# A change to a kernel

A Trainium2 kernel in raw Bass. Each change is traced through the code before it is run; then its result is given, and at the end why.

## The inputs

From the reference program:

~~~python
D_MODEL = 1024
BATCH = 1
SEQ = 512
DEPTH = 1
PLE_DIM = 256
MLA_HEADS = 4
QK_NOPE_DIM = 128
QK_ROPE_DIM = 64
QK_HEAD_DIM = QK_NOPE_DIM + QK_ROPE_DIM
V_HEAD_DIM = 128
Q_LORA_RANK = 256
KV_LORA_RANK = 128
ROPE_THETA = 10000.0
MLA_WIDTH = MLA_HEADS * V_HEAD_DIM
Q_BLOCK = 128
MLSTM_HEADS = 4
MLSTM_HEAD_DIM = 128
MLSTM_WIDTH = MLSTM_HEADS * MLSTM_HEAD_DIM
CONV_WIDTH = 4
CHUNK = 64
D_MIX = MLA_WIDTH + MLSTM_WIDTH
IN_SIZES = (Q_LORA_RANK, KV_LORA_RANK, QK_ROPE_DIM, MLSTM_WIDTH, MLSTM_WIDTH, MLSTM_WIDTH, MLSTM_WIDTH, MLSTM_HEADS, MLSTM_HEADS)
D_IN = sum(IN_SIZES)
D_FF = ((8 * D_MODEL + 3 * 256 - 1) // (3 * 256)) * 256
EPS = 1e-6
DIFF_HEADS = 4
DIFF_HEAD_DIM = 64
DIFF_WIDTH = DIFF_HEADS * 2 * DIFF_HEAD_DIM
FOX_HEADS = 8
FOX_HEAD_DIM = 64
FOX_WIDTH = FOX_HEADS * FOX_HEAD_DIM
MIX_WIDTH = DIFF_WIDTH + FOX_WIDTH
IN_COLS = 3 * DIFF_WIDTH + 3 * FOX_WIDTH + FOX_HEADS
D_FF_2 = 4 * D_MODEL
N_BUCKETS = 32
MAX_DISTANCE = 128
NEG = -1e30
def setup_inputs(seed=0):
    out = dict(first_inputs(seed))
    for name, value in second_inputs(seed + 1).items():
        if name != "x":
            out[name + "_2"] = value
    return out
def setup_inputs(seed=0):
    import zlib
    import numpy as np
    out = dict(_drawn_inputs(seed))
    spreads = {}
    factors = {'q_norm': 4.841,
     'kv_norm': 2.756,
     'conv_b': 14.835,
     'gate_bias_i': 200.0,
     'b_f_2': 48.032,
     'lam_q1_2': 200.0,
     'lam_k1_2': 4.229,
     'lam_q2_2': 120.336,
     'lam_k2_2': 21.592,
     'subln_g_2': 2.743,
     'mlstm_norm': 5.226}
    for name, (base, spread) in spreads.items():
        noise = np.random.default_rng([zlib.crc32(name.encode()), seed]).standard_normal(out[name].shape)
        drawn = base * np.exp(spread * noise) if base else spread * noise
        out[name] = __import__('jax').numpy.asarray(drawn.astype(out[name].dtype))
    for name, factor in factors.items():
        out[name] = (out[name] * factor).astype(out[name].dtype)
    return out
~~~

## The kernel

This version passes the check below. Parts that the changes do not touch are left out, as marked.

~~~python
import math
from contextlib import ExitStack
import numpy as np
import concourse.bass as bass
from concourse import mybir
F32 = mybir.dt.float32
F32R = mybir.dt.float32r
I32 = mybir.dt.int32
ALU = mybir.AluOpType
ACT = mybir.ActivationFunctionType
AXIS_X = mybir.AxisListType.X
P = 128
S = 512
ST = S // P
D = 1024
KD = D // P
EPS = 1e-6
NEG = -1e30
Q_RANK, KV_RANK, ROPE, NOPE, MLA_V, MLA_H = 256, 128, 64, 128, 128, 4
ML_H, ML_D, ML_W, TAPS = 4, 128, 512, 4
FF1 = 2816
KF1 = FF1 // P
PLE = 256
C_KV, C_ROPE = Q_RANK, Q_RANK + KV_RANK
C_MQ = C_ROPE + ROPE
C_MK, C_MV, C_MO, C_MI = (C_MQ + n * ML_W for n in (1, 2, 3, 4))
C_MF = C_MI + ML_H
MLA_SCALE = float(np.float32((NOPE + ROPE) ** -0.5))
ML_SCALE = float(np.float32(ML_D ** -0.5))
GATE_F_ROW = 32
DF_H, DF_D, FX_H, FX_D = 4, 64, 8, 64
W2 = 512
FF2 = 4096
HALF2 = FF2 // P // 2
LAMBDA_INIT = 0.8 - 0.6 * math.exp(-0.3 * 0)
DF_SCALE = DF_D ** -0.5
FX_SCALE = FX_D ** -0.5
BUCKETS, MAX_DISTANCE = 32, 128
BIAS_W = 3 * P
DOWN = 2.0 ** -32
CLAMP = 2.0 ** 58
OVERFLOWS = 2.0 ** 28.5
SLAB = 8
PHASES = [("mv", 4), ("gates1", 1), ("mq", 4), ("mk", 4), ("mo0", 1), ("mo1", 1), ("mo2", 1), ("mo3", 1),
          ("cq0", 1), ("cq1", 1), ("ckv", 1), ("kpe", 1), ("uqpe", 1), ("ukv", 1),
          ("uq", 1), ("out1", KD), ("glu", 2 * KF1), ("down1", 3 * KD), ("proj", 2), ("ple", KD),
          ("dv", 4), ("dq0", 1), ("dk0", 1), ("dq1", 1), ("dk1", 1), ("dq2", 1), ("dk2", 1), ("dq3", 1), ("dk3", 1),
          ("fq0", 1), ("fk0", 1), ("fq1", 1), ("fk1", 1), ("gates2", 1), ("fv", 4),
          ("fq2", 1), ("fk2", 1), ("fq3", 1), ("fk3", 1), ("out2", KD),
          ("up_0", HALF2), ("down_0", 2 * KD), ("up_1", HALF2), ("down_1", 2 * KD)]
GROUP = 4
SLAB0, NSLABS = {}, 0
for _name, _n in PHASES:
    SLAB0[_name] = NSLABS
    NSLABS += _n
COLS, NCOLS = {}, 0
for _name, _n in [("attn_pre_norm", 8), ("attn_post_norm", 8), ("ffn_pre_norm", 8), ("ffn_post_norm", 8),
                  ("ln_attn_pre_2", 8), ("ln_attn_post_2", 8), ("ln_mlp_pre_2", 8), ("ln_mlp_post_2", 8),
                  ("q_norm", 2), ("kv_norm", 1), ("mlstm_norm", 4), ("subln", 1), ("conv_w", 32), ("conv_b", 8),
                  ("gate_bias", 2), ("b_f_2", 1), ("lam", 4), ("eps", 1), ("eps_down", 1), ("one", 1),
                  ("inv_freq", 1), ("sign", 1), ("half_pi", 1)]:
    COLS[_name] = NCOLS
    NCOLS += _n
NORMS = ([("attn_pre", KD, KD - 1)] + [(f"ml{h}", 1, 0) for h in range(ML_H - 1)] + [("cq", 2, 0), ("ckv", 1, 0), ("ml3", 1, 0)]
         + [("attn_post", KD, KD + 1), ("ffn_pre", KD, KD - 1), ("ffn_post", KD, KD + 1), ("pre_2", KD, KD - 1)]
         + [(f"df{h}", 1, 0) for h in range(DF_H)]
         + [("post_2", KD, KD + 1), ("mlp_pre_2", KD, KD - 1), ("mlp_post_2", KD, KD + 1)])
NORM_NO, SQ0, ADD0 = {}, {}, {}
_sq = _add = 0
for _n, (_name, _t, _a) in enumerate(NORMS):
    NORM_NO[_name], SQ0[_name], ADD0[_name] = _n, _sq, _add
    _sq += _t
    _add += _a
ADDS = {name: a for name, _, a in NORMS}
SPLITS = ([f"mv{t}" for t in range(ST)] + [f"mq{h}" for h in range(4)] + [f"mk{h}" for h in range(4)] + ["r"]
          + ["cq0", "cq1", "ckv", "kpe0", "kpe1", "qpe0", "qpe1"] + [f"v{t}" for t in range(ST)]
# ... lines 77 to 83 stand in the diff
PER_UNIT = {"ml": (2, 1), "mla": (1, 1), "df": (2, 2), "fx": (1, 1)}
FILLS = {"ml": {0: "mo2", 1: "mo3", 17: "cq0", 18: "cq1", 19: "ckv", 20: "kpe"},
         "mla": {0: "qn1", 2: "qn2", 4: "qn3"},
         "df": {0: "dk1", 1: "dq2", 2: "dk2", 3: "dq3", 4: "dk3", 5: "fq0", 6: "fk0", 8: "fq1", 9: "fk1"},
         "fx": {0: "fq2", 1: "fk2", 2: "fq3", 3: "fk3"}}
PROJECTED = ["dq0", "dk0", "dq1", "dk1", "dq2", "dk2", "dq3", "dk3", "fq0", "fk0", "fq1", "fk1", "fq2", "fk2", "fq3", "fk3"]
SCORE0, EXP0, UNIT0, HEAD0 = {}, {}, {}, {}
_s = _e = _u = _h = 0
for _name in ATTN:
    SCORE0[_name], EXP0[_name], UNIT0[_name], HEAD0[_name] = _s, _e, _u, _h
    _s += HEADS[_name] * ST * PER_UNIT[_name][0]
    _e += HEADS[_name] * ST * PER_UNIT[_name][1]
    _u += HEADS[_name] * ST
    _h += HEADS[_name]
NEXP = _e
LAG_EXP, LAG_NORM, LAG_T, LAG_LO, LAG_PV = 1, 2, 3, 4, 5
LAG_HEAD = LAG_PV + ST
LAG_TAIL = {"ml": LAG_PV + 1, "mla": LAG_PV + 1, "df": LAG_HEAD + 2, "fx": LAG_PV + 1}
PAIR_START, PAIR_COLS = (0, 3 * P), 11 * P
MIX_HI, MIX_LO, SET = 0, 8, 16
QH, QL, KH, KL, VH, VL, ROWS_HI, ROWS_LO, SEL, BIAS = (SET + n for n in (0, 4, 8, 12, 16, 20, 24, 25, 26, 24))
A_QPE_H, A_QPE_L, A_KH, A_KL, A_KPE_H, A_KPE_L, A_VH, A_VL = (SET + n for n in (8, 10, 12, 16, 20, 21, 22, 26))
ARENA = SET + 30
PROB, MO, TMP, SSUM, SQ, RSTD, NTILES = 0, 4, 8, 10, 11, 13, 14
RANK_SQ = (PROB + 3, SQ + 1, MO + 2)
POS, TURNS = MO, MO + 1
SIN, COS = POS, TURNS
PT_BANKS, STAT_BANK = (3, 4), 7
SCORE_BANKS = {"ml": (0, 1, 2, 6), "mla": (0, 1, 2), "df": (0, 1, 2, 6), "fx": (0, 1, 2)}
CTX_BANKS = {"ml": (5,), "mla": (5, 6), "df": (5,), "fx": (5, 6)}
def at(n, it, per):
    return it * per + n
def at_head(a, step, lag):
    h = (step - lag) // ST
    return h if step >= lag and (step - lag) % ST == 0 and h < HEADS[a] - (a == "ml") else None
def first_turn(it):
    return isinstance(it, int) and it == 0
def plan_psum(sem):
    uses, freed = {}, {}
    def use(key, bank, full, free, turns=1, step=0):
        uses[key] = (bank, freed.get(bank), full)
        freed[bank] = (free[0], free[1] + (turns - 1) * step)
    def slab(name, n=0):
        return (sem.slab_used, SLAB0[name] + n + 1)
    def split(name):
        return (sem.operand_lo, SPLIT_NO[name] + 1)
    def stat(name, used, value, bank_of=STAT_BANK):
        n = NORM_NO[name]
        use(("stat", name), bank_of, (sem.stat_ready, n + 1), (sem.root_done, n + 1))
        use(("spread", name), bank_of, (sem.spread_ready, n + 1), (used, value))
    def fill(key):
        if key[:2] == "qn":
            filled = slab("uq") if key == "qn3" else (sem.operand_filled, int(key[2]))
            use(key, STAT_BANK, filled, split(key))
        elif key[:2] == "mo":
            use(key, STAT_BANK, slab(key), (sem.gate_in, int(key[2]) + 1))
        else:
            use(key, STAT_BANK, slab(key), (sem.projected, PROJECTED.index(key) + 1))
    def attention(a, tail=None):
        per, _ = PER_UNIT[a]
        for step in range(HEADS[a] * ST + LAG_TAIL[a]):
            if tail and at_head(a, step, LAG_HEAD + 1) is not None:
                h = at_head(a, step, LAG_HEAD + 1)
                stat(f"{a}{h}", sem.head_normed, tail + h)
            if step in FILLS[a] and step < HEADS[a] * ST:
                fill(FILLS[a][step])
        for u in range(HEADS[a] * ST):
            for j in range(per):
                n = SCORE0[a] + per * u + j
# ... lines 153 to 215 left out
    for t in range(ST):
        use(f"fv{t}", t + 3, slab("fv", 3), split(f"fv{t}"))
# ... lines 218 to 236 left out
class Semaphores:
    def __init__(self, new):
        self.slab_hi = new("slab_hi")
        self.slab_lo = new("slab_lo")
# ... lines 241 to 270 left out
        self.operand_hi = new("operand_hi")
        self.operand_lo = new("operand_lo")
# ... lines 273 to 318 left out
        self.forget_cum = new("forget_cum")
# ... lines 320 to 327 left out
def build(nc, xT, pT_in, pos_in, cols_in, square_in, onehot_in, relb_in, stream, out):
    scratch = nc.dram_tensor("bias_rows", [DF_H, S], F32, kind="Internal").ap()
    with ExitStack() as ctx:
# ... lines 331 to 334 left out
        arena = sb("arena", [P, ARENA, S], F32R)
        tiles = sb("tiles", [P, NTILES, S], F32)
# ... lines 337 to 355 left out
        def t(n):
            return tiles[:, n]
        def ar(n):
            return arena[:, n]
        def col(name, n=0):
            return cols[:, COLS[name] + n:COLS[name] + n + 1]
        sem = Semaphores(lambda name: ctx.enter_context(nc.semaphore(name)))
# ... lines 363 to 369 left out
        onehot, rel_bias, bias_rows = tiles[0:BUCKETS, PROB], tiles[0:BUCKETS, PROB + 1, 0:DF_H], tiles[64:64 + DF_H, PROB + 2]
        def bias_tile(part, h):
            flat = arena[:, BIAS:BIAS + 6].rearrange("p t n -> p (t n)")
# ... lines 373 to 395 left out
        def conv_tile(n):
            return tiles[:, MO + n % 2]
        def conv_input(n):
            return tiles[:, MO + 2 + n % 2]
# ... lines 400 to 403 left out
        def _(sp):
# ... lines 405 to 410 left out
            with sp.Fori(1, NSLABS // 2) as it:
                for n in range(2):
                    sp.wait_ge(sem.slab_lo, it * 2 + (n - 1))
                    load(it * 2 + n, n)
            for n in range(NSLABS // 2 * 2, NSLABS):
                sp.wait_ge(sem.slab_lo, n - 1)
# ... lines 417 to 422 left out
        def _(pool):
# ... lines 424 to 445 left out
            pool.dma_start(tiles[:, MO:MO + DF_H, 0:BIAS_W], skewed).then_inc(sem.bias_loaded, 16)
# ... lines 447 to 450 left out
        def _(pe):
# ... lines 452 to 462 left out
            def arrived(name, n=0, it=0, step=0):
                s = SLAB0[name] + n
                pe.wait_ge(sem.slab_lo, at(s + 1, it, step))
# ... lines 466 to 468 left out
            def pair(hi, lo, rows=slice(0, P), cols_=slice(0, S)):
                return arena[rows, hi, cols_], arena[rows, lo, cols_]
# ... lines 471 to 528 left out
            def attention(a, score, values, tail, fill=projection):
                units = HEADS[a] * ST
                for step in range(units + LAG_TAIL[a]):
# ... lines 532 to 561 left out
                    if 0 <= v < units:
# ... lines 563 to 565 left out
                        src = PROB + prob_slot(a, v)
                        for j in range(i + 1):
                            last = pe.transpose(o[:, j * P:(j + 1) * P], tiles[:, src, j * P:(j + 1) * P], ident)
# ... lines 569 to 592 left out
            for n in range(2):
                for i in range(ST):
                    c = (n * ST + i) * ML_H
                    last = pe.transpose(o[:, c:c + ML_H], tiles[0:ML_H, TMP + n, i * P:(i + 1) * P], square[0:ML_H, 0, 0:ML_H])
            last.then_inc(sem.gate_cols_ready, 1)
            def ml_score(n, h, i):
                w = (i + 1) * P
                o = claim(("score", "ml", n, 0))
                if i == 0:
                    pe.wait_ge(sem.operand_lo, SPLIT_NO["r"] + 1)
                if n == 0:
                    pe.wait_ge(sem.sel_set, 1)
                sel = arena[0:ML_H, SEL + h // 4, (h % 4) * P:(h % 4 + 1) * P]
                pe.matmul(o[:, 0:w], sel, arena[0:ML_H, ROWS_HI, 0:w], start=True, stop=False)
                pe.matmul(o[:, 0:w], sel, arena[0:ML_H, ROWS_LO, 0:w], start=False, stop=False)
# ... lines 608 to 618 left out
            pe.wait_ge(sem.operand_lo, SPLIT_NO["cq1"] + 1)
# ... lines 620 to 623 left out
            pe.wait_ge(sem.operand_lo, SPLIT_NO["ckv"] + 1)
# ... lines 625 to 635 left out
            def mla_score(n, h, i):
                w = (i + 1) * P
                o = claim(("score", "mla", n, 0))
                if i == 0:
                    pe.wait_ge(sem.operand_lo, SPLIT_NO[f"qn{h}"] + 1)
                rows = slice((h % 2) * ROPE, (h % 2 + 1) * ROPE)
                three(o[:, 0:w], pair(QH + h, QL + h, cols_=slice(i * P, w)), pair(A_KH + h, A_KL + h, cols_=slice(0, w)), True, False)
                three(o[:, 0:w], pair(A_QPE_H + h // 2, A_QPE_L + h // 2, rows, slice(i * P, w)),
                      pair(A_KPE_H, A_KPE_L, rows, slice(0, w)), False, False)
# ... lines 645 to 698 left out
            pe.wait_ge(sem.operand_lo, SPLIT_NO["p1"] + 1)
# ... lines 700 to 723 left out
            def df_score(n, h, i):
                w = (i + 1) * P
                if n == 0:
                    pe.wait_ge(sem.operand_lo, SPLIT_NO["bias3"] + 1)
                if i == 0:
                    pe.wait_ge(sem.operand_lo, SPLIT_NO[f"dk{h}"] + 1)
                near = min(w, BIAS_W)
                for j in range(2):
                    rows = slice(j * DF_D, (j + 1) * DF_D)
                    o = claim(("score", "df", n, j))
                    three(o[:, 0:w], pair(QH + h, QL + h, rows, slice(i * P, w)), pair(KH + h, KL + h, rows, slice(0, w)), True, False)
# ... lines 735 to 741 left out
            tokens("fv", "fv")
            def fx_score(n, h, i):
                w = (i + 1) * P
                o = claim(("score", "fx", n, 0))
                if n == 0:
                    pe.wait_ge(sem.operand_lo, SPLIT_NO["ncum"] + 1)
                if i == 0:
                    pe.wait_ge(sem.operand_lo, SPLIT_NO[f"fk{h // 2}"] + 1)
                rows = slice((h % 2) * FX_D, (h % 2 + 1) * FX_D)
                three(o[:, 0:w], pair(QH + h // 2, QL + h // 2, rows, slice(i * P, w)),
                      pair(KH + h // 2, KL + h // 2, rows, slice(0, w)), True, False)
                sel = arena[0:FX_H, SEL + h // 4, (h % 4) * P:(h % 4 + 1) * P]
                pe.matmul(o[:, 0:w], sel, arena[0:FX_H, ROWS_HI, 0:w], start=False, stop=False)
                pe.matmul(o[:, 0:w], sel, arena[0:FX_H, ROWS_LO, 0:w], start=False, stop=False)
# ... lines 756 to 800 left out
        def _(act):
            def slab_hi(s, it=0, step=0):
                s += 1
                if isinstance(it, int) and at(s, it, step) >= NSLABS:
                    return
                act.wait_ge(slab_loaded[s % 2], at((s // 2 + 1) * 16, it, step // 2 * 16))
                if s >= 2:
                    act.wait_ge(sem.slab_used, at(s - 1, it, step))
                nc.scalar.activation(w_hi[:, s % 2], raw[:, s % 2], ACT.Copy).then_inc(sem.slab_hi, 1)
            def operand_hi(name, dst, src, scale=1.0):
                nc.scalar.activation(dst, src, ACT.Copy, scale=scale).then_inc(sem.operand_hi, 1)
# ... lines 812 to 826 left out
            def pre_hi(r, ready, s, norm=None, gain=None, also=None):
                for k in range(KD):
# ... lines 829 to 834 left out
                    if k % 2:
                        slab_hi(s + k // 2)
# ... lines 837 to 840 left out
            def tokens_hi(name, dst, norm=None):
                if norm:
                    act.wait_ge(sem.rstd_done, NORM_NO[norm] + 1)
                for i in range(ST):
                    operand_hi(None, ar(dst + i), full(act, f"{name}{i}")[:, :], rstds[:, NORM_NO[norm], i:i + 1] if norm else 1.0)
            def attention(a, softmax, head, filled=None):
# ... lines 847 to 849 left out
                for step in range(units + LAG_TAIL[a]):
# ... lines 851 to 866 left out
                    if step in FILLS[a] and a != "mla":
                        slab_hi(SLAB0[FILLS[a][step]])
                    head(step)
            def softmax_exp(a):
                def run(n, h, i, j):
# ... lines 872 to 875 left out
                    nc.scalar.activation(tiles[:, PROB + exp_slot(a, n, j), 0:w], o[:, 0:w], ACT.Exp, bias=negmax[:, e:e + 1],
# ... lines 877 to 879 left out
            slab_hi(-1)
# ... lines 881 to 883 left out
            slab_hi(SLAB0["gates1"])
            tokens_hi("mv", VH, "attn_pre")
            rows_of_factors("attn_pre")
            slab_hi(SLAB0["mq"])
            act.wait_ge(sem.gate_abs, 1)
            e_row, l_row = tiles[0:ML_H, PROB + 1], tiles[0:ML_H, PROB + 2]
# ... lines 890 to 893 left out
            def convolved(n):
# ... lines 895 to 899 left out
                operand_hi(f"{name}{h}", ar((QH if n < 4 else KH) + h), acc, 1.0 if n < 4 else ML_SCALE)
            for n in range(8):
                name, h = ("mq", "mk")[n // 4], n % 4
                slab_hi(SLAB0["mq"] + n + 1)
                if n >= 2:
                    act.wait_ge(sem.operand_lo, SPLIT_NO["mq0"] + n - 1)
# ... lines 906 to 911 left out
            slab_hi(SLAB0["mo1"])
            act.wait_ge(sem.r_done, 1)
            operand_hi("r", arena[0:ML_H, ROWS_HI], tiles[0:ML_H, PROB])
# ... lines 915 to 919 left out
            def ml_filled(key):
                if key[:2] == "cq":
# ... lines 922 to 929 left out
                    nc.scalar.activation(t(RANK_SQ[n]), t(PROB + n), ACT.Square).then_inc(sem.sq_done, 1)
# ... lines 931 to 934 left out
            def ml_exp(n, h, i, j):
# ... lines 936 to 939 left out
                nc.scalar.activation(tiles[:, PROB + exp_slot("ml", n, 0), 0:w], o[:, 0:w], ACT.Exp,
# ... lines 941 to 961 left out
            slab_hi(SLAB0["uqpe"])
            act.wait_ge(sem.head_normed, ML_H - 1)
            act.wait_ge(sem.rank_copied, 3)
            nc.scalar.activation(t(RANK_SQ[2]), t(PROB + 2), ACT.Square).then_inc(sem.sq_done, 1)
# ... lines 966 to 968 left out
            for n, name in enumerate(("cq0", "cq1", "ckv")):
                act.wait_ge(sem.rank_scaled, n + 1)
                operand_hi(name, u_hi[:, n], t(PROB + n))
            act.wait_ge(sem.rope_added, 1)
            for n in range(2):
                operand_hi(f"kpe{n}", arena[n * ROPE:(n + 1) * ROPE, A_KPE_H], tiles[0:ROPE, TMP])
            root("ml3", P)
            slab_hi(SLAB0["ukv"])
            for n in range(2):
                act.wait_ge(sem.rope_added, 2 + n)
                operand_hi(f"qpe{n}", ar(A_QPE_H + n), t(TMP), MLA_SCALE)
            tokens_hi("v", A_VH)
            for h in range(MLA_H):
                operand_hi(f"kn{h}", ar(A_KH + h), full(act, f"kn{h}")[:, :])
            def mla_filled(key):
                operand_hi(key, ar(QH + int(key[2])), full(act, key)[:, :], MLA_SCALE)
                if key == "qn3":
                    slab_hi(SLAB0["uq"])
            mla_filled("qn0")
            def plain_head(a, rows):
                def run(step):
# ... lines 990 to 993 left out
                    if h is not None:
                        r, tile = rows(h)
                        nc.scalar.activation(arena[r, MIX_HI + tile], full(act, ("ctx", a, h))[r, :], ACT.Copy).then_inc(sem.mix_hi, 1)
                return run
            attention("mla", softmax_exp("mla"), plain_head("mla", lambda h: (slice(0, P), h)), mla_filled)
            def copy_and_square(name, norm, slabs, it):
                for i in range(2):
                    for n in range(slabs):
                        slab_hi(SLAB0[name] + slabs * i + n, it, 2 * slabs)
# ... lines 1003 to 1007 left out
                    nc.scalar.activation(tiles[:, m], o[:, :], ACT.Copy).then_inc(sem.out_copied, 1)
# ... lines 1009 to 1012 left out
            root("attn_post", D)
            pre_hi(1, lambda k: act.wait_ge(sem.h_done, k + 1), SLAB0["glu"], "ffn_pre", "ffn_pre_norm")
            def glu(it):
                for i in range(4):
                    if not isinstance(it, int) or 4 * it + i > GROUP + 2:
                        slab_hi(SLAB0["glu"] + i, it, 4)
                    m = i // 2
                    if i % 2 == 0:
                        act.wait_ge(sem.gate_scaled, at(m + 1, it, 2))
                        nc.scalar.activation(t(TMP + m), t(TMP + m), ACT.Silu).then_inc(sem.silu_done, 1)
                    else:
                        act.wait_ge(sem.hidden_scaled, at(m + 1, it, 2))
                        nc.scalar.activation(arena[:, at(m, it, 2)], t(SQ + m), ACT.Copy).then_inc(sem.hidden_hi, 1)
                        if first_turn(it):
                            slab_hi(SLAB0["glu"] + GROUP + 1 + m)
            rows_of_factors("ffn_pre")
            slab_hi(SLAB0["glu"] + GROUP)
            glu(0)
            glu(1)
            with act.Fori(2, KF1 // 2) as it:
                glu(it)
            nc.scalar.activation(root_table[:, :], col("one"), ACT.Sqrt)
            copy_and_square("down1", "ffn_post", 3, 0)
            act.wait_ge(sem.p_loaded, 32)
            for k in range(2):
                operand_hi(f"p{k}", u_hi[:, 6 + k], t(TMP + k))
            with act.Fori(1, KD // 2) as it:
                copy_and_square("down1", "ffn_post", 3, it)
            root("ffn_post", D)
            for n in range(2):
                slab_hi(SLAB0["proj"] + n)
            def keep_projection(k):
                for n in range(k + 1 if k else 0, min(k + 2, KD)):
                    act.wait_ge(sem.y_scaled, KD + n + 1)
                    nc.scalar.activation(t(n), full(act, f"proj{n}")[:, :], ACT.Copy).then_inc(sem.proj_done, 1)
            pre_hi(2, lambda k: act.wait_ge(sem.h_done, KD + k + 1), SLAB0["ple"], also=keep_projection)
            def ple(it):
                for i in range(2):
                    if it >= GROUP // 2:
                        slab_hi(SLAB0["ple"] + 2 * it + i)
                    o = full(act, ("first", "ple", 2 * it + i) if it < GROUP // 2 else ("ple", i), it, 0 if it < GROUP // 2 else 2)
                    if it:
                        act.wait_ge(sem.h_done, 2 * KD + 2 * it + i - 1)
                    nc.scalar.activation(t(TMP + i), o[:, :], ACT.Sigmoid).then_inc(sem.ple_sigmoid, 1)
            for it in range(KD // 2):
                ple(it)
            pre_hi(3, lambda k: act.wait_ge(sem.h_done, 2 * KD + k + 1), SLAB0["dv"], "pre_2", "ln_attn_pre_2")
            slab_hi(SLAB0["dq0"])
            tokens_hi("dv", VH, "pre_2")
            rows_of_factors("pre_2")
            def projected_hi(key):
                n, h = PROJECTED.index(key), int(key[2])
                scale = {"dq": DF_SCALE, "fq": FX_SCALE}.get(key[:2], 1.0)
                act.wait_ge(sem.projected, n + 1)
                operand_hi(key, ar((QH if key[1] == "q" else KH) + h), t(TMP), scale)
            projected_hi("dq0")
            slab_hi(SLAB0["dk0"])
            projected_hi("dk0")
            slab_hi(SLAB0["dq1"])
            act.wait_ge(sem.bias_loaded, 16)
            for b in range(DF_H):
                operand_hi(f"bias{b}", bias_tile(0, b), tiles[:, MO + b, 0:BIAS_W])
            projected_hi("dq1")
            def df_ctx(h):
                act.wait_ge(sem.ctx_scaled, h + 1)
                square_into(f"df{h}", 0, t(SQ + h % 2))
            attention("df", softmax_exp("df"), normed_head("df", 0, df_ctx), projected_hi)
            slab_hi(SLAB0["gates2"])
            act.wait_ge(sem.forget_abs, 1)
            e_row, l_row = tiles[0:FX_H, PROB + 1], tiles[0:FX_H, PROB + 2]
# ... lines 1083 to 1093 stand in the diff
            with act.Fori(1, KD // 2) as it:
                copy_and_square("out2", "post_2", 1, it)
            root("post_2", D)
            pre_hi(4, lambda k: act.wait_ge(sem.h_done, 3 * KD + k + 1), SLAB0["up_0"], "mlp_pre_2", "ln_mlp_pre_2")
            slab_hi(SLAB0["up_0"] + GROUP)
            rows_of_factors("mlp_pre_2")
            for half in range(2):
                first = KF1 + half * HALF2
                def up(it, half=half, first=first):
                    for i in range(2):
                        grouped = half == 0 and isinstance(it, int) and it < GROUP // 2
                        if not (half == 0 and isinstance(it, int) and 2 * it + i <= GROUP + 3):
                            slab_hi(SLAB0[f"up_{half}"] + i, it, 2)
                        act.wait_ge(sem.hidden_scaled, at(first + i + 1, it, 2))
                        nc.scalar.activation(arena[:, at(i, it, 2)], t(SQ + i), ACT.Copy).then_inc(sem.hidden_hi, 1)
                        if half == 0 and isinstance(it, int) and it <= GROUP // 2 and i == 0:
                            slab_hi(SLAB0["up_0"] + GROUP + 1 + it)
                peeled = 1 if half else GROUP // 2 + 2
                for it in range(peeled):
                    up(it)
                with act.Fori(peeled, HALF2 // 2) as it:
                    up(it)
                def down(it, half=half):
                    for i in range(2):
                        for n in range(2):
                            slab_hi(SLAB0[f"down_{half}"] + 2 * i + n, it, 4)
                        m = at(i, it, 2)
                        if half == 0:
                            o = full(act, ("down", 0, i), it, 4)
                            nc.scalar.activation(tiles[:, m], o[:, :], ACT.Copy).then_inc(sem.half_copied, 1)
                        else:
                            act.wait_ge(sem.half_added, at(i + 1, it, 2))
                            if not first_turn(it):
                                act.wait_ge(sem.ssum_done, at(ADD0["mlp_post_2"] + i, it, 2))
                            nc.scalar.activation(t(SQ + i), tiles[:, m], ACT.Square).then_inc(sem.sq_done, 1)
                down(0)
                with act.Fori(1, KD // 2 - half) as it:
                    down(it)
                if half == 1:
                    down(KD // 2 - 1)
            root("mlp_post_2", D)
        @block.vector
        def _(dve):
            steps = [0]
            def link(ins):
                steps[0] += 1
                ins.then_inc(sem.dve_step, 1)
                dve.wait_ge(sem.dve_step, steps[0])
            def tt(o, a, b, op):
                return nc.vector.tensor_tensor(o, a, b, op)
            def stt(o, a, s, b, op0, op1, accum_out=None):
                return nc.vector.scalar_tensor_tensor(o, a, s, b, op0, op1, accum_out=accum_out)
            def low(dst, src, hi, scale=1.0):
                if isinstance(scale, float) and scale == 1.0:
                    return tt(dst, src, hi.bitcast(F32), ALU.subtract)
                return stt(dst, src, scale, hi.bitcast(F32), ALU.mult, ALU.subtract)
            def slab_lo(s, it=0, step=0):
                s += 1
                if isinstance(it, int) and at(s, it, step) >= NSLABS:
                    return
                dve.wait_ge(sem.slab_hi, at(s + 1, it, step))
                low(w_lo[:, s % 2], raw[:, s % 2], w_hi[:, s % 2]).then_inc(sem.slab_lo, 1)
            def operand_lo(name, dst, src, hi, scale=1.0):
                dve.wait_ge(sem.operand_hi, SPLIT_NO[name] + 1)
                low(dst, src, hi, scale).then_inc(sem.operand_lo, 1)
            def split_bank(name, hi, lo, scale=1.0):
                operand_lo(name, ar(lo), bank[uses[name][0]][:, :], ar(hi), scale)
            def tokens_lo(name, hi, lo, norm=None):
                for i in range(ST):
                    split_bank(f"{name}{i}", hi + i, lo + i, rstds[:, NORM_NO[norm], i:i + 1] if norm else 1.0)
# ... lines 1164 to 1181 left out
            def pre_lo(k, r, s, norm=None, gain=None):
# ... lines 1183 to 1187 left out
                if k % 2:
                    slab_lo(s + k // 2)
# ... lines 1190 to 1223 left out
            def attention(a, normalise, maxima, head, taken, split=None):
                units = HEADS[a] * ST
                for step in range(units + LAG_TAIL[a]):
# ... lines 1227 to 1240 left out
                    if step in FILLS[a] and a != "mla":
                        slab_lo(SLAB0[FILLS[a][step]])
# ... lines 1243 to 1263 left out
            def one_softmax(a):
                def run(v, e, w):
                    p = tiles[:, PROB + exp_slot(a, v, 0), 0:w]
# ... lines 1267 to 1273 left out
            def set_selectors():
                for h in range(FX_H):
                    ins = nc.vector.tensor_copy(arena[0:FX_H, SEL + h // 4, (h % 4) * P:(h % 4 + 1) * P],
                                                square[0:FX_H, 0, h:h + 1].to_broadcast([FX_H, P]))
# ... lines 1278 to 1280 left out
            slab_lo(-1)
# ... lines 1282 to 1285 left out
            slab_lo(SLAB0["gates1"])
            tokens_lo("mv", VH, VL, "attn_pre")
            rows = slice(0, ML_H)
            f_rows = slice(GATE_F_ROW, GATE_F_ROW + ML_H)
            r, a, l, f = (tiles[rows, PROB + n] for n in range(4))
            m, bm, zero = tiles[rows, TMP], tiles[rows, TMP + 1], tiles[rows, SQ]
# ... lines 1292 to 1294 left out
            tt(f, o[f_rows, :], tiles[f_rows, RSTD], ALU.mult)
            link(tt(r, o[rows, :], tiles[rows, RSTD], ALU.mult))
            nc.vector.tensor_scalar(f, f, cols[rows, c + 1:c + 2], None, ALU.add).then_inc(sem.gate_rows, 1)
            nc.vector.tensor_scalar(r, r, cols[rows, c:c + 1], None, ALU.add).then_inc(sem.gate_rows, 1)
# ... lines 1299 to 1301 left out
            slab_lo(SLAB0["mq"])
            def convolved(n):
                name, h = ("mq", "mk")[n // 4], n % 4
                dve.wait_ge(sem.conv_silu, n + 1)
                operand_lo(f"{name}{h}", ar((QL if n < 4 else KL) + h), conv_tile(n), ar((QH if n < 4 else KH) + h),
                           1.0 if n < 4 else ML_SCALE)
            for n in range(8):
# ... lines 1309 to 1314 left out
                slab_lo(SLAB0["mq"] + n + 1)
# ... lines 1316 to 1324 left out
            def rank(key):
                n = ("cq0", "cq1", "ckv").index(key)
                tt(t(PROB + n), full(dve, key)[:, :], t(RSTD), ALU.mult).then_inc(sem.rank_copied, 1)
            def ml_taken(key):
# ... lines 1329 to 1331 left out
                elif key[0] == "m":
                    h = int(key[2])
                    z = full(dve, key)
                    dve.wait_ge(sem.operand_lo, SPLIT_NO["mk3"] + 1)
# ... lines 1336 to 1343 left out
            operand_lo("r", arena[rows, ROWS_LO], r, arena[rows, ROWS_HI])
            ml_taken("mo0")
            slab_lo(SLAB0["mo1"])
            ml_taken("mo1")
            dve.wait_ge(sem.gate_cols_done, 1)
            def ml_gate(step, units):
# ... lines 1350 to 1359 left out
                p = tiles[:, PROB + prob_slot("ml", v), 0:w]
                stt(p, o[:, 0:w], 1.0, tiles[:, PROB + exp_slot("ml", v, 0), 0:w], ALU.mult, ALU.mult,
# ... lines 1362 to 1368 left out
            def mix_low(a, h, r, tile, src):
                dve.wait_ge(sem.mix_hi, HEAD0[a] + h + 1)
                low(arena[r, MIX_LO + tile], src, arena[r, MIX_HI + tile]).then_inc(sem.mix_lo, 1)
# ... lines 1372 to 1407 left out
            slab_lo(SLAB0["uqpe"])
# ... lines 1409 to 1411 left out
            for n in range(2):
                stt(t(PROB + n), t(PROB + n), col("q_norm", n), factor[:, :], ALU.mult, ALU.mult).then_inc(sem.rank_scaled, 1)
            factor = rstd("ckv")
            stt(t(PROB + 2), t(PROB + 2), col("kv_norm"), factor[:, :], ALU.mult, ALU.mult).then_inc(sem.rank_scaled, 1)
            for n, name in enumerate(("cq0", "cq1", "ckv")):
                operand_lo(name, u_lo[:, n], t(PROB + n), u_hi[:, n])
# ... lines 1418 to 1421 left out
            link(tt(tiles[low_rows, TMP], o[low_rows, :], tiles[low_rows, COS], ALU.mult))
            tt(tiles[low_rows, TMP + 1], o[high_rows, :], tiles[high_rows, SIN], ALU.mult).then_inc(sem.rope_read, 1)
            dve.wait_ge(sem.rope_read, 1)
            link(tt(tiles[low_rows, TMP], tiles[low_rows, TMP], tiles[low_rows, TMP + 1], ALU.add))
            tt(tiles[low_rows, TMP], tiles[low_rows, TMP], tiles[low_rows, RSTD], ALU.mult).then_inc(sem.rope_added, 1)
            for n in range(2):
                operand_lo(f"kpe{n}", arena[n * ROPE:(n + 1) * ROPE, A_KPE_L], tiles[low_rows, TMP], arena[low_rows, A_KPE_H])
            inverse_root("ml3")
            slab_lo(SLAB0["ukv"])
            for n in range(2):
                o, swapped = full(dve, f"qpe{2 * n}"), full(dve, f"qpe{2 * n + 1}")
                dve.wait_ge(sem.operand_lo, SPLIT_NO["qpe0" if n else "kpe1"] + 1)
# ... lines 1434 to 1437 left out
                operand_lo(f"qpe{n}", ar(A_QPE_L + n), t(TMP), ar(A_QPE_H + n), MLA_SCALE)
# ... lines 1439 to 1441 left out
            def mla_split(key):
                split_bank(key, QH + int(key[2]), QL + int(key[2]), MLA_SCALE)
                if key == "qn3":
                    slab_lo(SLAB0["uq"])
# ... lines 1446 to 1458 left out
            def sum_squares(name, norm, slabs, it):
                for i in range(2):
                    for n in range(slabs):
                        slab_lo(SLAB0[name] + slabs * i + n, it, 2 * slabs)
# ... lines 1463 to 1469 left out
            def hidden(m, tile, lo, first, it):
                dve.wait_ge(sem.hidden_hi, at(first + tile + 1, it, 2))
                low(arena[:, at(lo + tile, it, 2)], t(SQ + m), arena[:, at(tile, it, 2)]).then_inc(sem.hidden_lo, 1)
            def glu(it):
                for i in range(4):
                    if not isinstance(it, int) or 4 * it + i > GROUP + 2:
                        slab_lo(SLAB0["glu"] + i, it, 4)
# ... lines 1477 to 1482 left out
                    else:
# ... lines 1484 to 1488 left out
                        if first_turn(it):
                            slab_lo(SLAB0["glu"] + GROUP + 1 + m)
            slab_lo(SLAB0["glu"] + GROUP)
# ... lines 1492 to 1498 left out
            for k in range(2):
                operand_lo(f"p{k}", u_lo[:, 6 + k], t(TMP + k), u_hi[:, 6 + k])
# ... lines 1501 to 1503 left out
            for n in range(2):
                slab_lo(SLAB0["proj"] + n)
            post_norm("ffn_post", "ffn_post_norm", lambda k: pre_lo(k, 2, SLAB0["ple"]))
            def ple(m):
                if m >= GROUP:
                    slab_lo(SLAB0["ple"] + m)
                gate = t(TMP + m % 2)
                dve.wait_ge(sem.ple_sigmoid, m + 1)
                tt(gate, gate, t(m), ALU.mult).then_inc(sem.ple_scaled, 1)
                dve.wait_ge(sem.ple_scaled, m + 1)
                tt(h_sb[:, m], h_sb[:, m], gate, ALU.add).then_inc(sem.h_done, 1)
            for m in range(KD):
                ple(m)
            for k in range(KD):
                pre_lo(k, 3, SLAB0["dv"], "pre_2", "ln_attn_pre_2")
            slab_lo(SLAB0["dq0"])
            tokens_lo("dv", VH, VL, "pre_2")
            have_factors(3)
            def projected(key):
                n = PROJECTED.index(key)
                o = full(dve, key)
                if n:
                    dve.wait_ge(sem.operand_lo, SPLIT_NO[PROJECTED[n - 1]] + 1)
                tt(t(TMP), o[:, :], t(RSTD), ALU.mult).then_inc(sem.projected, 1)
            def projected_lo(key):
                n, h = PROJECTED.index(key), int(key[2])
                scale = {"dq": DF_SCALE, "fq": FX_SCALE}.get(key[:2], 1.0)
                hi, lo = (QH, QL) if key[1] == "q" else (KH, KL)
                operand_lo(key, ar(lo + h), t(TMP), ar(hi + h), scale)
            projected("dq0")
            projected_lo("dq0")
            slab_lo(SLAB0["dk0"])
            projected("dk0")
            projected_lo("dk0")
            slab_lo(SLAB0["dq1"])
            for b in range(DF_H):
                operand_lo(f"bias{b}", bias_tile(1, b), tiles[:, MO + b, 0:BIAS_W], bias_tile(0, b))
            projected("dq1")
            projected_lo("dq1")
            def differential(v, e, w):
                p0, p1 = (tiles[:, PROB + exp_slot("df", v, j), 0:w] for j in range(2))
                link(tt(lam_inv[:, :], rowinv[:, e + 1:e + 2], lam[:, :], ALU.mult))
                link(nc.vector.tensor_scalar(p1, p1, lam_inv[:, 0:1], None, ALU.mult))
                return stt(p0, p0, rowinv[:, e:e + 1], p1, ALU.mult, ALU.subtract)
            def df_head(step):
                h = at_head("df", step, LAG_HEAD)
                if h is not None:
                    o = full(dve, ("ctx", "df", h))
                    link(nc.vector.tensor_scalar(t(SQ + h % 2), o[:, :], DOWN, CLAMP, ALU.mult, ALU.min))
                    nc.vector.tensor_scalar(t(SQ + h % 2), t(SQ + h % 2), -CLAMP, None, ALU.max).then_inc(sem.ctx_scaled, 1)
                h = at_head("df", step, LAG_HEAD + 2)
                if h is not None:
                    inverse_root(f"df{h}")
                h = at_head("df", step, LAG_HEAD + 3)
                if h is not None:
                    factor = rstd(f"df{h}")
                    stt(t(TMP + 1), t(SQ + h % 2), sub_gain[:, 0:1], factor[:, :], ALU.mult, ALU.mult).then_inc(sem.head_normed, 1)
                h = at_head("df", step, LAG_HEAD + 4)
                if h is not None:
                    mix_low("df", h, slice(0, P), h, t(TMP + 1))
            attention("df", softmax("df", differential), row_maxima("df"), df_head, projected, projected_lo)
            slab_lo(SLAB0["gates2"])
            dve.wait_ge(sem.ctx_ready, UNIT0["fx"] // 2)
            set_selectors()
            rows = slice(0, FX_H)
            a, l, f, zero = tiles[rows, PROB + 1], tiles[rows, PROB + 2], tiles[rows, PROB + 3], tiles[rows, SQ]
            c = COLS["b_f_2"]
            o = full(dve, "gates2")
            link(tt(f, o[rows, :], tiles[rows, RSTD], ALU.mult))
            nc.vector.tensor_scalar(f, f, cols[rows, c:c + 1], None, ALU.add).then_inc(sem.forget_row, 1)
            nc.vector.memset(zero, 0.0)
            dve.wait_ge(sem.forget_row, 1)
            stt(a, f, -1.0, f, ALU.mult, ALU.max).then_inc(sem.forget_abs, 1)
# ... lines 1577 to 1586 stand in the diff
            with dve.Fori(1, KD // 2) as it:
                sum_squares("out2", "post_2", 1, it)
            inverse_root("post_2")
            post_norm("post_2", "ln_attn_post_2", lambda k: pre_lo(k, 4, SLAB0["up_0"], "mlp_pre_2", "ln_mlp_pre_2"))
            slab_lo(SLAB0["up_0"] + GROUP)
            clear_sum("mlp_post_2")
            have_factors(4)
            for half in range(2):
                first = KF1 + half * HALF2
                def up(it, half=half, first=first):
                    for i in range(2):
                        if not (half == 0 and isinstance(it, int) and 2 * it + i <= GROUP + 3):
                            slab_lo(SLAB0[f"up_{half}"] + i, it, 2)
                        n = half * HALF2 + i + 1
                        grouped = half == 0 and isinstance(it, int) and it < GROUP // 2
                        if grouped:
                            o = full(dve, ("first", "up", 2 * it + i))
                        elif half == 0 and isinstance(it, int) and it == GROUP // 2:
                            o = full(dve, ("second", "up", i))
                        else:
                            o = full(dve, ("up", half, i), it, 2)
                        stt(t(TMP + i), o[:, :], 0.0, t(RSTD), ALU.max, ALU.mult).then_inc(sem.relu_done, 1)
                        if not (first_turn(it) and i == 0):
                            hidden(1 - i, i - 1, HALF2, first, it)
                        dve.wait_ge(sem.relu_done, at(n, it, 2))
                        tt(t(SQ + i), t(TMP + i), t(TMP + i), ALU.mult).then_inc(sem.hidden_scaled, 1)
                        if half == 0 and isinstance(it, int) and it <= GROUP // 2 and i == 0:
                            slab_lo(SLAB0["up_0"] + GROUP + 1 + it)
                peeled = 1 if half else GROUP // 2 + 2
                for it in range(peeled):
                    up(it)
                with dve.Fori(peeled, HALF2 // 2) as it:
                    up(it)
                hidden(1, HALF2 - 1, HALF2, first, 0)
                def down(it, half=half):
                    for i in range(2):
                        for n in range(2):
                            slab_lo(SLAB0[f"down_{half}"] + 2 * i + n, it, 4)
                        if half == 1:
                            o = full(dve, ("down", 1, i), it, 4)
                            m = at(i, it, 2)
                            tt(tiles[:, m], tiles[:, m], o[:, :], ALU.add).then_inc(sem.half_added, 1)
                            add_square("mlp_post_2", i, it, 2, before=1 + i)
                down(0)
                with dve.Fori(1, KD // 2 - half) as it:
                    down(it)
                if half == 1:
                    down(KD // 2 - 1)
            inverse_root("mlp_post_2")
            post_norm("mlp_post_2", "ln_mlp_post_2")
def blocks(w, rows, columns):
    return np.concatenate([w[r * P:(r + 1) * P, c] for r in rows for c in columns], axis=1)
def by_feature(w, columns):
    return [blocks(w, range(k, min(k + SLAB, len(w) // P)), [columns]) for k in range(0, len(w) // P, SLAB)]
def by_token(w, c):
    return [blocks(w, [2 * n, 2 * n + 1], [slice(c, c + S)]) for n in range(KD // 2)]
def by_group(w):
    return by_token(w, 0)
def each_tile(w, c, width):
    return [slab for n in range(c, c + width, P) for slab in by_feature(w, slice(n, n + P))]
def pack(i):
    w = i["w_in"]
    zeros = np.zeros((D, P), np.float32)
    gates1, gates2 = zeros.copy(), zeros.copy()
    gates1[:, 0:ML_H] = w[:, C_MI:C_MI + ML_H]
    gates1[:, GATE_F_ROW:GATE_F_ROW + ML_H] = w[:, C_MF:C_MF + ML_H]
    swap = np.r_[ROPE // 2:ROPE, 0:ROPE // 2]
    slabs = by_token(w, C_MV) + by_feature(gates1, slice(0, P))
    for c in (C_MQ, C_MK, C_MO):
        slabs += each_tile(w, c, ML_W)
# ... lines 1657 to 1681 left out
    gates2[:, 0:FX_H] = w[:, 6 * W2:6 * W2 + FX_H]
# ... lines 1683 to 1697 left out
def columns(i):
# ... lines 1699 to 1708 left out
    c[0:FX_H, COLS["b_f_2"]] = i["b_f_2"]
# ... lines 1710 to 1748 left out
~~~

## The check

Each version is built for the chip and then run in the instruction-level simulator with its race detector on. The run must end, and the outputs must be finite and agree with the reference within bounds. A version can fail by a data race, a semaphore race, a deadlock, NaN or inf, wrong values, a read of memory that it has not written, or a refusal by the build. The simulator fills memory that was never written with NaN and refuses most reads of bytes that still belong to an earlier tile.

## Change 1, to the kernel above

~~~diff
--- before.py
+++ after.py
@@ -77,7 +77,7 @@
           + [f"kn{h}" for h in range(4)] + [f"qn{h}" for h in range(4)] + ["p0", "p1"]
           + [f"dv{t}" for t in range(ST)] + ["dq0", "dk0"] + [f"bias{h}" for h in range(4)]
           + ["dq1", "dk1", "dq2", "dk2", "dq3", "dk3", "fq0", "fk0", "fq1", "fk1"]
-          + [f"fv{t}" for t in range(ST)] + ["ncum", "fq2", "fk2", "fq3", "fk3"])
+          + ["ncum"] + [f"fv{t}" for t in range(ST)] + ["fq2", "fk2", "fq3", "fk3"])
 SPLIT_NO = {name: n for n, name in enumerate(SPLITS)}
 ATTN = ["ml", "mla", "df", "fx"]
 HEADS = {"ml": ML_H, "mla": MLA_H, "df": DF_H, "fx": FX_H}
@@ -1083,11 +1083,13 @@
             nc.scalar.activation(e_row, e_row, ACT.Exp, scale=-1.0).then_inc(sem.act_step, 1)
             act.wait_ge(sem.act_step, 2)
             nc.scalar.activation(l_row, e_row, ACT.Ln, bias=cols[0:FX_H, COLS["one"]:COLS["one"] + 1]).then_inc(sem.forget_log, 1)
-            for n in range(4):
+            for n in range(2):
+                slab_hi(SLAB0["fv"] + n)
+            act.wait_ge(sem.forget_cum, 1)
+            operand_hi("ncum", arena[0:FX_H, ROWS_HI], tiles[0:FX_H, PROB + 3])
+            for n in range(2, 4):
                 slab_hi(SLAB0["fv"] + n)
             tokens_hi("fv", VH, "pre_2")
-            act.wait_ge(sem.forget_cum, 1)
-            operand_hi("ncum", arena[0:FX_H, ROWS_HI], tiles[0:FX_H, PROB + 3])
             attention("fx", softmax_exp("fx"), plain_head("fx", fx_rows), projected_hi)
             nc.scalar.activation(root_table[:, :], col("one"), ACT.Sqrt)
             copy_and_square("out2", "post_2", 1, 0)
@@ -1577,10 +1579,12 @@
             dve.wait_ge(sem.forget_log, 1)
             link(stt(a, f, 0.0, l, ALU.min, ALU.subtract))
             nc.vector.tensor_tensor_scan(f, zero, a, 0.0, ALU.add, ALU.subtract).then_inc(sem.forget_cum, 1)
-            for n in range(4):
+            for n in range(2):
+                slab_lo(SLAB0["fv"] + n)
+            operand_lo("ncum", arena[rows, ROWS_LO], f, arena[rows, ROWS_HI])
+            for n in range(2, 4):
                 slab_lo(SLAB0["fv"] + n)
             tokens_lo("fv", VH, VL, "pre_2")
-            operand_lo("ncum", arena[rows, ROWS_LO], f, arena[rows, ROWS_HI])
             attention("fx", softmax("fx", one_softmax("fx")), row_maxima("fx"), plain_head("fx", fx_rows), projected, projected_lo)
             clear_sum("post_2")
             sum_squares("out2", "post_2", 1, 0)
~~~

### Trace

1. The hunks in order:
- `SPLITS`: "ncum" moves from behind `fv3` to in front of `fv0`. This renumbers `SPLIT_NO` for `ncum` and `fv0..fv3`, hence the waits on `operand_hi` and `operand_lo` and the PSUM frees of banks 3 to 6.
- ScalarE: the `forget_cum` wait and the `ROWS_HI` write move between `slab_hi(fv+1)` and `slab_hi(fv+2)`.
- VectorE: the `ROWS_LO` write moves to the same place among the `slab_lo` calls.

2. Counts. Let F be `SPLIT_NO["fk1"]`. Previously fv0..fv3 were F+1..F+4 and ncum was F+5. Now ncum is F+1, fv0..fv3 are F+2..F+5, and fq2 stays F+6. ScalarE issues ncum, fv0..fv3, then the `fx` fills. VectorE issues the same sequence. `operand_lo("ncum")` waits for `operand_hi` at F+2, the value ncum's own increment gives. fv0 waits for F+3 and fv3 for F+6. The totals match the table. Each semaphore is raised here by one engine, so no other engine's increment can satisfy those waits.

3. Does the split slab loop deadlock? `slab_hi(fv+0)` converts slab fv+1 and waits for `slab_used` at fv, meaning slab fv-1 is used. `slab_hi(fv+1)` converts fv+2 and needs fv+0 used. VectorE issues `forget_cum` before either matching `slab_lo`, needing only `forget_log`, which ScalarE issued earlier. VectorE then lowers fv+1 and fv+2, and waits for ncum's high half. ScalarE reaches that half after its two conversions and the scan. TensorE's use of fv+0 needs its already lowered slab and free banks, not ncum. Slabs fv+3 and fv+4 follow on both engines. The edges form no loop.

4. Are the operands of ncum written first? ScalarE reads `tiles[0:FX_H, PROB + 3]` after `forget_cum`, attached to the scan that writes `f`. VectorE reads the same rows after `operand_hi`, which follows that wait, so its own scan is finished too. `rows` and `f` are not rebound by the slab calls. The dtypes and shapes are those of the old calls.

5. Can the earlier row write hit bias tiles still being read? `BIAS` and `ROWS_HI` are both SET+24, and `ROWS_LO` is SET+25. The write formerly also came after the fv banks were full. Now `forget_cum` covers it. VectorE waited on `ctx_ready` at UNIT0["fx"]//2 = 24 and then on `full(dve, "gates2")` before the scan. The `fx` scores come after `tokens("fv", "fv")`, while the gates2 slab follows df in `PHASES`. The Trainium skill's TensorE page says matmuls complete in program order. A full gates2 bank therefore lies behind all df scores. `set_selectors` writes SEL in the same overlapped region behind the earlier `ctx_ready` wait. This conflict closes.

6. Can the first `fx` exponentials overwrite `f`? `fx_score` at n=0 waits for `operand_lo` at F+2, raised by the instruction that finishes reading `f` on VectorE. ScalarE exponentials consume that score and are issued later. PROB+1 and PROB+2 were last read before the scan. The selectors were written before ncum's low half on the same FIFO VectorE queue.

7. The old ncum value, F+6, also implied that all V tiles were split; F+2 does not. Can a value product read unfinished VH or VL? Scores may start with fv splits pending, and touch Q, K, rows, the selectors, `ident_r`, `mask_r` and banks 0 to 2 only. Unit 0 reaches its value product at step 6, together with unit 1. Before that, `pe.transpose` reads `PROB` tiles normalised by VectorE inside `attention("fx", ...)`, issued behind `tokens_lo("fv")`. VectorE is strict FIFO, and each low split waited for its ScalarE high split. A wait for normalised probabilities thus covers all eight V tiles. The exact transpose wait is left out, but it guards data made only there.

8. Could transposes or contexts enter banks holding fv? `use(f"fv{t}", t + 3, ..., split(f"fv{t}"))` frees banks 3, 4, 5, 6 at F+3, F+4, F+5, F+6 through the renumbered table. PT banks are 3 and 4, contexts 5 and 6, so their first claims wait for those values. Bank 7 is used by fill fq2. Its `projected` waits for `operand_lo` at F+1, which still marks fk1 done; `TMP` was last read there. fv and ncum do not use TMP.

9. The riskiest new access is TensorE's first value read of V after a score admitted at F+2. It closes through VectorE's order, fv low splits before fx normalisation, reinforced by the bank frees. Counts agree, the slab order has no cycle, and the overlaid rows are guarded by gates2. The forecast is a pass, with residual doubt in the unprinted wait lines.

Verdict before the run: it passes the check (chance of passing: 93 in 100).

### Result

The version passed the check.

## Why change 1 passed

A near version deadlocked:

~~~text
DeadlockException: Deadlock detected!
simulate(): machine quiescent with 54 timeline(s) still parked — deadlock:
  core 0 I-183: parked on SemWait { wait: SyncWait { sync_type: semaphore, id: 109, ant_name: Some("sq_done"), wait_mode: sem_ge_imm, wait_value: Some(61), wait_reg: None }, receive_overhead_ns: 35 }
  core 0 I-3619: parked on SemWait { wait: SyncWait { sync_type: semaphore, id: 101, ant_name: Some("slab_lo"), wait_mode: sem_ge_imm, wait_value: Some(131), wait_reg: None }, receive_overhead_ns: 29 }
~~~

From that version to this one:

~~~diff
--- before.py
+++ after.py
@@ -78,5 +78,5 @@
           + [f"dv{t}" for t in range(ST)] + ["dq0", "dk0"] + [f"bias{h}" for h in range(4)]
           + ["dq1", "dk1", "dq2", "dk2", "dq3", "dk3", "fq0", "fk0", "fq1", "fk1"]
-          + [f"fv{t}" for t in range(ST)] + ["ncum", "fq2", "fk2", "fq3", "fk3"])
+          + ["ncum"] + [f"fv{t}" for t in range(ST)] + ["fq2", "fk2", "fq3", "fk3"])
 SPLIT_NO = {name: n for n, name in enumerate(SPLITS)}
 ATTN = ["ml", "mla", "df", "fx"]
~~~

The move is safest or weakest in its count. `operand_lo` waits for `operand_hi` at `SPLIT_NO[name] + 1`, so the table must follow issue order. With `fk1` at index 53, the new `+ ["ncum"] + [f"fv{t}" for t in range(ST)]` gives ncum index 54. VectorE waits for 55, exactly what ScalarE's ncum copy raises.

The near version differs only in that line. Its ncum index is 58, so VectorE waits for 59 while ScalarE has raised 55. The other four increments are the fv copies, which need full fv banks. Slabs fv+1 and fv+2 are lowered, but the lowering of the last fv slab stands behind the stuck wait. That slab is number 130, and `pe.wait_ge(sem.slab_lo, at(s + 1, it, step))` asks for 131, the value parked in the message at I-3619, likely TensorE's. The `sq_done` wait for 61 lies beyond the 59 squares through post_2, so it is likely a bystander. VectorE's own wait is not among the two printed entries.

The reused rows, the V tiles and the fv banks stay ordered by the gates2 bank wait, the VectorE queue and the renumbered frees.

On a chip. No chip run of this version is shown, and a pass in the simulator leaves that open.

The trace in hindsight. The forecast was right. Step 2 decided it: F+2 is 55 in value, and fq2 keeps index 59. Step 3 also holds: slabs fv+1 and fv+2 are lowered without ncum. Step 6 is false in "PROB+1 and PROB+2 were last read before the scan": PROB+1 is `a`, which `tensor_tensor_scan(f, zero, a, 0.0, ...)` itself reads; only PROB+2 was finished earlier. It does no harm, since `forget_cum` rises on that scan. Steps 5 and 7 rest partly on left-out TensorE lines, the place of gates2 and the transpose wait. The passing run settles those doubts for the simulator only.

To carry over. When a split is moved in the issue order of both engines and its semaphore value comes from its index in a table, check that the table moved with it, and compute the awaited value against the increments issued before it.
